# A change to a kernel

A Trainium2 kernel in raw Bass. Each change is traced through the code before it is run; then its result is given, and at the end why.

## The inputs

From the reference program:

~~~python
D_MODEL = 1024
BATCH = 1
SEQ = 1024
DEPTH = 2
GRID_W = 64
CTX_LEN = 256
N_MIXERS = 3
HEAD_DIM = 64
ROT_FREQS = HEAD_DIM // 4
ROPE_THETA = 10000.0
Q_BLOCK = 128
DIFF_HEADS = D_MODEL // (2 * HEAD_DIM)
DIFF_V_DIM = 2 * HEAD_DIM
SWA_Q_HEADS = D_MODEL // HEAD_DIM
SWA_KV_HEADS = 4
SWA_GROUP = SWA_Q_HEADS // SWA_KV_HEADS
WINDOW = 128
FOURIER_GROUPS = 4
FOURIER_GROUP_DIM = D_MODEL // FOURIER_GROUPS
N_GROUPS = 4
EXPERTS_PER_GROUP = 8
N_EXPERTS = N_GROUPS * EXPERTS_PER_GROUP
TOP_K = 2
D_EXPERT = 512
MOE_BLOCK = 128
EPS = 1e-6
NEG_INF = -1e30
kernel_name = 'hybrid_diffusion_trunk_diffattn_swa_fnet_hmoe'
_drawn_inputs = setup_inputs
def setup_inputs(seed: int = 0) -> dict:
    key = jax.random.key(seed)
    ks = iter(jax.random.split(key, 40))
    def nrm(shape, scale):
        return scale * jax.random.normal(next(ks), shape, jnp.float32)
    d = D_MODEL
    n_a = len(range(0, DEPTH, N_MIXERS))
    n_b = len(range(1, DEPTH, N_MIXERS))
    n_f = len(range(2, DEPTH, N_MIXERS))
    return {
        'x': nrm((BATCH, SEQ, d), 1.0),
        'c': nrm((BATCH, d), 1.0),
        'ctx': nrm((BATCH, CTX_LEN, d), 1.0),
        'c_ctx': nrm((d,), 1.0),
        'ada_w': nrm((DEPTH, d, 6 * d), 0.5 * d ** -0.5),
        'ada_b': nrm((DEPTH, 6 * d), 0.02),
        'norm1_g': 1.0 + nrm((DEPTH, d), 0.05),
        'norm2_g': 1.0 + nrm((DEPTH, d), 0.05),
        'a_wqkv': nrm((n_a, d, 3 * DIFF_HEADS * 2 * HEAD_DIM), d ** -0.5),
        'a_wo': nrm((n_a, DIFF_HEADS * DIFF_V_DIM, d), (DIFF_HEADS * DIFF_V_DIM) ** -0.5),
        'a_q_norm': 1.0 + nrm((n_a, HEAD_DIM), 0.05),
        'a_k_norm': 1.0 + nrm((n_a, HEAD_DIM), 0.05),
        'a_lambda_q1': nrm((n_a, HEAD_DIM), 0.1),
        'a_lambda_k1': nrm((n_a, HEAD_DIM), 0.1),
        'a_lambda_q2': nrm((n_a, HEAD_DIM), 0.1),
        'a_lambda_k2': nrm((n_a, HEAD_DIM), 0.1),
        'a_subln_g': 1.0 + nrm((n_a, DIFF_V_DIM), 0.05),
        'b_wqkv': nrm((n_b, d, (SWA_Q_HEADS + 2 * SWA_KV_HEADS) * HEAD_DIM), d ** -0.5),
        'b_wo': nrm((n_b, SWA_Q_HEADS * HEAD_DIM, d), (SWA_Q_HEADS * HEAD_DIM) ** -0.5),
        'b_q_norm': 1.0 + nrm((n_b, HEAD_DIM), 0.05),
        'b_k_norm': 1.0 + nrm((n_b, HEAD_DIM), 0.05),
        'b_sink': nrm((n_b, SWA_Q_HEADS), 0.5),
        'f_wo': nrm((n_f, d, d), d ** -0.5),
        'r_w1': nrm((DEPTH, d, N_GROUPS), d ** -0.5),
        'r_b1': nrm((DEPTH, N_GROUPS), 0.01),
        'r_w2': nrm((DEPTH, N_GROUPS, d, EXPERTS_PER_GROUP), d ** -0.5),
        'r_b2': nrm((DEPTH, N_GROUPS, EXPERTS_PER_GROUP), 0.01),
        'e_w13': nrm((DEPTH, N_EXPERTS, d, 2 * D_EXPERT), d ** -0.5),
        'e_w2': nrm((DEPTH, N_EXPERTS, D_EXPERT, d), D_EXPERT ** -0.5),
    }
def setup_inputs(seed=0):
    import zlib
    import numpy as np
    out = dict(_drawn_inputs(seed))
    spreads = {}
    factors = {'norm1_g': 4.963,
     'a_q_norm': 8.0,
     'a_k_norm': 8.0,
     'a_lambda_q1': 4.972,
     'a_lambda_q2': 8.0,
     'a_lambda_k2': 4.891,
     'a_subln_g': 3.336,
     'b_q_norm': 8.0,
     'b_k_norm': 8.0,
     'b_sink': 8.0,
     'r_b1': 8.0,
     'r_b2': 8.0}
    for name, (base, spread) in spreads.items():
        noise = np.random.default_rng([zlib.crc32(name.encode()), seed]).standard_normal(out[name].shape)
        drawn = base * np.exp(spread * noise) if base else spread * noise
        out[name] = __import__('jax').numpy.asarray(drawn.astype(out[name].dtype))
    for name, factor in factors.items():
        out[name] = (out[name] * factor).astype(out[name].dtype)
    return out
~~~

## The kernel

This version passes the check below. Parts that the changes do not touch are left out, as marked.

~~~python
import math
import concourse.bass as bass
from concourse import mybir
F32 = mybir.dt.float32
BF16 = mybir.dt.bfloat16
F32R = mybir.dt.float32r
I32 = mybir.dt.int32
ALU = mybir.AluOpType
ACT = mybir.ActivationFunctionType
AX = mybir.AxisListType.X
P = 128
D = 1024
KD = D // P
SEQ, CTX = 1024, 256
TX, TC = SEQ // P, CTX // P
TA = TX + TC
NTOK = SEQ + CTX
HALF = 512
# ... lines 19 to 35 left out
    order = [NE - len(FIXED[l]) + n for n in range(len(FIXED[l]))]
# ... lines 37 to 45 left out
    order, own = row_order(l)
# ... lines 47 to 58 left out
UNITS, FIRST, OWN = zip(*(row_plan(l) for l in range(2)))
assert all([r for r, at, size in UNITS[l][0]] == list(range(NE - len(FIXED[l]), NE)) for l in range(2))
NU = [len(units) for units in UNITS]
# ... lines 62 to 64 left out
C_ID, C_TRI, C_IOTA, C_PREV, C_NEXT = 0, 128, 256, 384, 512
# ... lines 66 to 70 left out
def build(nc, x, c, ctx, c_ctx, ada_w, ada_b, norm1_g, norm2_g, a_wqkv, a_wo, a_q_norm, a_k_norm,
# ... lines 72 to 81 left out
    y_d = dram("y_d", [2 * NTOK, D])
# ... lines 83 to 86 left out
    ident = cst[:, C_ID:C_ID + P]
# ... lines 88 to 109 left out
    wsel = sb("wsel", [P, 2, TA])
# ... lines 111 to 128 left out
    psum = nc.alloc_psum_tensor("psum", [P, 8, HALF], F32)
    def sem(name):
        return nc.alloc_semaphore(name)
    s_phase = sem("s_phase")
    phases = {}
    def phase_end(eng, drain=True):
# ... lines 135 to 137 left out
        else:
            eng.sem_inc(s_phase, 1)
# ... lines 140 to 171 left out
    def settled(eng, s, value):
        eng.wait_ge(s, value)
        if not isinstance(value, int):
            eng.sem_inc(s_settled, 1)
# ... lines 176 to 223 left out
    fxa = nc.alloc_sbuf_tensor_at("last_x", [P, 3, D], F32, offset=arena0_at + 178304 + 4 * D)
# ... lines 225 to 247 left out
        order = [(chunk, t) for chunk, section in enumerate(sections) for t in range(section[3])]
# ... lines 249 to 280 left out
    def load_qkv(sp, l, chunk):
        C = chunk + 6 * l
        sp.wait_ge(s_qwfree, C + 1)
        sp.dma_start(qw[:, C % 2], WQKV[l].rearrange("(k p) n -> p k n", p=P)[:, :, part_of(l, chunk) * HALF:(part_of(l, chunk) + 1) * HALF]).then_inc(s_qw[C % 2], 16)
# ... lines 285 to 295 left out
    def load_y(sp, t):
        tile = TILE_ORDER[1][t]
        sp.dma_start(py2[:, t % 2], y_d[tile * 2 * P:(tile + 1) * 2 * P, :].rearrange("(p c) n -> p c n", c=2)).then_inc(s_px[t % 2], 16)
    def sp_ahead(sp):
        sp.wait_ge(s_fbtab, 1)
# ... lines 301 to 344 left out
        for par in range(2):
# ... lines 346 to 367 left out
    def pe_front(pe, l):
# ... lines 369 to 379 left out
        def product(u):
# ... lines 381 to 390 left out
            if u.last:
                pe.wait_ge(s_qacc, u.U + 1)
                pe.sem_inc(s_qwfree, 1)
# ... lines 394 to 401 left out
        if l == 0:
            pe.sem_inc(s_qwfree, 2)
            pe.wait_ge(s_crow, 64)
            nc.tensor.transpose(psum[:, 0, 0:32], crow[:, :], ident[0:32, 0:32]).then_inc(s_ct, 1)
# ... lines 406 to 437 left out
    def pe_value_pairs(pe):
# ... lines 439 to 470 left out
        pe.sem_inc(s_qwfree, 2)
# ... lines 472 to 485 left out
    def act_first_loads(act):
# ... lines 487 to 492 left out
        for l in range(2):
            for j in range(4):
                act.dma_start(adab[32 * j:32 * j + 2, 3 * l:3 * l + 3], ada_b[l:l + 1, :].rearrange("o (p j n) -> j o p n", p=3, j=4)[j].broadcast_to([2, 3, HALF])).then_inc(s_adabias, 16)
    def act_put_mod(act, p):
        act.wait_ge(s_adasum, 4 * (p + 1))
        for j in range(4):
            act.dma_start(mod_d[p // 3, :, p % 3 * PASS + j * HALF:p % 3 * PASS + (j + 1) * HALF], adab[32 * j:32 * j + 2, p]).then_inc(s_adaput, 16)
    def act_front(act, l):
        units = UNIT[l]
        def weigh(t):
# ... lines 503 to 507 left out
            nc.scalar.activation(pu[:, t % 2], py2[:, t % 2, 0], ACT.Copy, scale=wsel[:, 0, tile:tile + 1]).then_inc(s_py0, 1)
        def square(t):
# ... lines 510 to 513 left out
            nc.scalar.activation(psq[:, t % 2], (pu if l else pxt0)[:, t % 2], ACT.Square, scale=1 / 32, accum_out=pss[:, t % 2:t % 2 + 1]).then_inc(s_pss, 1)
# ... lines 515 to 525 left out
        def evac(u):
# ... lines 527 to 531 left out
            nc.scalar.activation(qstg[:, u.par, 0, 0:nb], psum[:, 2 + u.par, 0:nb * P].rearrange("p (b n) -> p b n", b=nb), ACT.Copy).then_inc(s_qhi, 1)
# ... lines 533 to 539 left out
        def take(u):
            act.wait_ge(s_qacc, u.U + 1)
            if u.kind == "v":
                at = (u.chunk - 4) * HALF
                nc.scalar.activation(V[:, u.t, at:at + HALF], psum[:, u.par, :], ACT.Copy).then_inc(s_qaccfree, 1)
            if u.kind == "kv":
                nc.scalar.activation(vstg[:, u.t, :], psum[:, u.par, 256:512], ACT.Copy)
            if u.heads:
                nc.scalar.activation(qsq[:, u.par, 0:u.heads * HD], psum[:, u.par, 0:u.heads * HD], ACT.Square, scale=1 / 8).then_inc(s_qsq, 1)
        if l == 0:
            act.sem_inc(s_qaccfree, 2)
            act.sem_inc(s_qst[0], 16)
            act.sem_inc(s_qst[1], 16)
# ... lines 553 to 600 left out
    def act_value_pairs(act):
        for g, (a, b) in enumerate(PAIRS):
# ... lines 603 to 605 left out
            nc.scalar.activation(vp[:, 0], psum[:, 7 * g % 4, :], ACT.Copy).then_inc(s_vc, 1)
# ... lines 607 to 643 left out
    def dve_columns(dve, l):
        dve.wait_ge(s_colt, l + 1)
        cols = psum[:, 6 if l else 2, :].rearrange("p (b j r) -> p b j r", b=4, j=4)
# ... lines 647 to 681 left out
    def dve_front(dve, l):
# ... lines 683 to 714 left out
        def rotate(u):
# ... lines 716 to 723 left out
            dve.sem_inc(s_qaccfree, 1)
# ... lines 725 to 730 left out
        if l == 0:
# ... lines 732 to 735 left out
            dve.sem_inc(s_qtr, 2)
            dve.sem_inc(s_qev, 2)
# ... lines 738 to 779 left out
    def dve_value_pairs(dve):
        V_ = nc.vector
        def sums(g):
# ... lines 783 to 790 left out
            dve.sem_inc(s_vd, 1)
# ... lines 792 to 803 left out
        for g, (a, b) in enumerate(PAIRS):
# ... lines 805 to 808 left out
            V_.tensor_tensor(V[:, a, 0:HALF], vp[:, 0], product(1), ALU.add).then_inc(s_vd, 1)
# ... lines 810 to 819 left out
            V_.tensor_tensor(V[:, b, 0:HALF], vp[:, 2], product(4), ALU.add).then_inc(s_vd, 1)
# ... lines 821 to 825 left out
            V_.tensor_tensor(V[:, a, HALF:], vp[:, 1], product(6), ALU.add).then_inc(s_vd, 1)
            if g + 2 < len(PAIRS):
                sums(g + 2)
        dve.sem_inc(s_qaccfree, 7 * len(PAIRS))
# ... lines 830 to 859 left out
    on = A("on", [P, 2, 2, P])
# ... lines 861 to 878 left out
    def load_wo(sp, l):
        for n in range(2):
            sp.dma_start(wo[:, :, n * HALF:(n + 1) * HALF], [a_wo, b_wo][l][0, :, n * HALF:(n + 1) * HALF].rearrange("(k p) n -> p k n", p=P)).then_inc(s_pw[n], 16)
# ... lines 882 to 889 left out
    def load_head(sp, h, only=None):
        buf = (h + 1) % 2
        for part in range(2):
            for m in range(2):
                if only in (None, 2 * part + m):
                    sp.dma_start(kT[buf][64 * part:64 * part + 64, m].bitcast(F32), qk_d[KD + h, part, 64 * m:64 * m + 64, :]).then_inc(s_kq[buf], 16)
# ... lines 896 to 899 left out
    def sp_att0(sp):
# ... lines 901 to 905 left out
        sp.wait_ge(s_score, 2 * (TX + 1) * (KD - 1))
# ... lines 907 to 918 left out
        for par in range(2):
# ... lines 920 to 949 left out
    def pe_att0(pe):
        def scores(n, m):
# ... lines 952 to 959 left out
            pieces = [(t, b, 0, lo, hi) for b, (lo, hi) in enumerate(((0, 512), (512, 1024), (1024, 1280)))]
            if t == TX:
                pieces = [(u, 0, i * CTX, SEQ, NTOK) for i, u in enumerate(query_tiles(n))]
# ... lines 963 to 966 left out
        def blocks(n, lo, hi, bank):
            for b in range(lo, hi):
                ins = nc.tensor.transpose(psum[:, bank, (b - lo) * P:(b - lo + 1) * P], prob0[:, 2 * (n % 2), b * P:(b + 1) * P], ident)
            return ins
        def turn_output(n, at):
            pe.wait_ge(s_on, n + 1)
            for i in range(len(query_tiles(n))):
                ins = nc.tensor.transpose(psum[:, 6, (at + i) * P:(at + i + 1) * P], on[:, n % 2, i], ident)
# ... lines 975 to 978 left out
        for n, (h, t) in enumerate(UNITS0):
# ... lines 980 to 996 left out
            if ins is None:
                pe.sem_inc(s_turn[2], 1)
# ... lines 999 to 1014 left out
    def act_att0(act):
        def expo(n, m):
            if n >= N0:
                return
            width = NTOK if UNITS0[n][1] < TX else CTX
            act.wait_ge(s_nmax, 2 * n + m + 1)
            for i in range(len(query_tiles(n))):
                part = slice(i * width, (i + 1) * width)
# ... lines 1023 to 1025 left out
        def square(n):
            act.wait_ge(s_raw, n + 1)
            for i in range(len(query_tiles(n))):
                ins = nc.scalar.activation(osq[:, n % 2, i], raw[:, n % 2, i], ACT.Square, scale=P ** -0.5, accum_out=ssq[:, n % 2, i:i + 1])
            ins.then_inc(s_sumsq, 1)
        def put(n, at):
            h, t = UNITS0[n]
            w = len(query_tiles(n))
            return nc.scalar.activation(oT[:, h, t * P:(t + w) * P], psum[:, 6, at * P:(at + w) * P], ACT.Copy, scale=subg[:, 0:1])
        expo(0, 0)
        expo(0, 1)
        for n, (h, t) in enumerate(UNITS0):
# ... lines 1038 to 1042 left out
            nc.scalar.activation(aT0[:, n % 2, 0:4, :], psum[:, 6, 0:4 * P].rearrange("p (b n) -> p b n", n=P), ACT.Copy).then_inc(s_took[0], 1)
# ... lines 1044 to 1046 left out
            if full:
                ins = nc.scalar.activation(aT0[:, n % 2, 8:10, :], psum[:, 6, 0:2 * P].rearrange("p (b n) -> p b n", n=P), ACT.Copy)
            if n >= 2:
                ins = put(n - 2, 2)
            if ins is None:
                act.sem_inc(s_took[2], 1)
# ... lines 1053 to 1058 left out
    def dve_att0(dve):
        def peak(n, m):
# ... lines 1061 to 1063 left out
            width = NTOK if w == 1 else CTX
            dve.wait_ge(s_score, 2 * n + m + 1)
            nc.vector.reduce_max(nmax0[:, n % 2, m, 0:w], psum[:, 3 * m:3 * m + 3, :].rearrange("p b n -> p (b n)")[:, 0:w * width].rearrange("p (w n) -> p w n", w=w), AX, negate=True).then_inc(s_nmax, 1)
        def weigh(n):
# ... lines 1068 to 1073 left out
            width = NTOK if full else CTX
            for i in range(w):
                part = slice(i * width, (i + 1) * width)
# ... lines 1077 to 1086 left out
        for n, (h, t) in enumerate(UNITS0):
# ... lines 1088 to 1100 left out
    def pe_att1(pe):
        NU = len(UNITS1)
        def scores(n, m):
            if n >= NU:
# ... lines 1105 to 1121 left out
            ins = product(psum[:, 3 * m, CTX:HALF], kall[:, g, lo:lo + 2 * P], mask_h[:, int(t == 0)].rearrange("p b n -> p (b n)"))
# ... lines 1123 to 1125 left out
        def turn(n, bank, lo, hi):
            for b in range(lo, hi):
                ins = nc.tensor.transpose(psum[:, bank, (b - lo) * P:(b - lo + 1) * P], prob1[:, 2 * (n % 2) + b % 2, b // 2 * P:(b // 2 + 1) * P], ident)
# ... lines 1129 to 1132 left out
        for n, (t, j) in enumerate(UNITS1):
# ... lines 1134 to 1146 left out
            else:
                pe.sem_inc(s_turn[2], 1)
# ... lines 1149 to 1157 left out
    def act_att1(act):
        NU = len(UNITS1)
        def expo(n, m):
            if n >= NU:
# ... lines 1162 to 1174 left out
        for n, (t, j) in enumerate(UNITS1):
            act.wait_ge(s_turn[0], N0 + n + 1)
            nc.scalar.activation(aT1[:, n % 2, 0:4, :], psum[:, 6, :].rearrange("p (b n) -> p b n", n=P), ACT.Copy).then_inc(s_took[0], 1)
# ... lines 1178 to 1180 left out
            if total > 8:
                nc.scalar.activation(aT1[:, n % 2, 8:total, :], psum[:, 6, 0:(total - 8) * P].rearrange("p (b n) -> p b n", n=P), ACT.Copy).then_inc(s_took[2], 1)
            else:
                act.sem_inc(s_took[2], 1)
            expo(n + 2, 0)
    def dve_att1(dve):
        NU = len(UNITS1)
        def peak(n, m):
            if n >= NU:
# ... lines 1190 to 1195 left out
        def weigh(n):
            if n >= NU:
# ... lines 1198 to 1211 left out
        for n, (t, j) in enumerate(UNITS1):
# ... lines 1213 to 1248 left out
    R = Arena("route", arena0_at + 178304)
# ... lines 1250 to 1266 left out
    h2T = A("h2T", [P, 2, KD, P])
# ... lines 1268 to 1270 left out
    wrs = A("wrs", [P, 2, KD, NG + NE])
    wsh = A("wsh", [P, 2, KD, NG + NE])
# ... lines 1273 to 1283 left out
    def sp_post(sp, l):
        def step(t, par):
# ... lines 1286 to 1292 left out
            if isinstance(t, int) and t < 2 - l:
                for n, src in enumerate([mod_d[l, t:t + 1, 2 * D:3 * D], mod_d[l, t:t + 1, 3 * D:4 * D],
# ... lines 1295 to 1307 left out
    def pe_post(pe, l):
        def turn(T, par):
# ... lines 1310 to 1312 left out
            for k in range(KD):
                ins = nc.tensor.transpose(psum[:, 4 + k // 4, (k % 4) * P:(k % 4 + 1) * P], x1[:, par, k * P:(k + 1) * P], ident)
# ... lines 1315 to 1319 left out
        def route(t, par):
# ... lines 1321 to 1327 left out
            for k in range(KD):
                ins = nc.tensor.matmul(psum[:, 6 + par, 0:NG + NE], h2T[:, par, k, :], wrs[:, s, k, :], start=(k == 0), stop=(k == KD - 1))
            ins.then_inc(s_rl, 1)
        def step(t, par):
            T = TA * l + t
            pe.wait_ge(s_x1, T + 1)
            for n in range(2):
                if t < 2:
                    pe.wait_ge(s_pw[n], 16 * (l + 1))
                for k in range(KD):
                    if n == 0 and t and k == KD // 2:
                        turn(T - 1, 1 - par)
                    ins = nc.tensor.matmul(psum[:, 2 * par + n, :], (oT1 if l else oT)[:, k, t * P:(t + 1) * P], wo[:, k, n * HALF:(n + 1) * HALF], start=(k == 0), stop=(k == KD - 1))
# ... lines 1341 to 1346 left out
        if l == 0:
            pe.sem_inc(s_pinfree, 2)
# ... lines 1349 to 1377 left out
    def dve_fixed(dve, l):
# ... lines 1379 to 1387 left out
        for n, r in enumerate(range(NE - len(FIXED[l]), NE)):
# ... lines 1389 to 1394 left out
    def dve_post(dve, l):
# ... lines 1396 to 1399 left out
        if l == 0:
            dve.sem_inc(s_x1, 2)
            dve.sem_inc(s_rld, 2)
            dve.sem_inc(s_h2td, 1)
        dve_fixed(dve, l)
        def router_weights(s):
            col_of = lambda n: rcol[:, s, n].unsqueeze(2).broadcast_to([P, KD, NG + NE])
# ... lines 1407 to 1429 left out
        def step(t, par):
# ... lines 1431 to 1442 left out
            dve.sem_inc(s_x1, 1)
            dve.sem_inc(s_pinfree, 1)
# ... lines 1445 to 1461 left out
    def act_post(act, l):
        if l == 0:
            for s in s_x1st + s_h2st:
                act.sem_inc(s, 16)
            act.sem_inc(s_h2ta, 1)
        def lower(t, par):
            T = TA * l + t
            act.wait_ge(s_h2t, T + 1)
            nc.scalar.activation(h2T[:, par, 0:4, :], psum[:, 4, :].rearrange("p (b n) -> p b n", b=4), ACT.Copy).then_inc(s_h2ta, 1)
            act.wait_ge(s_h2, T + 1)
            act.dma_start(h2_d[ds(t * P, P), :], h2[:, par]).then_inc(s_h2st[par], 16)
        def step(t, par):
# ... lines 1474 to 1477 left out
            nc.scalar.activation((hm if l else xsq)[:, par], x1[:, par], ACT.Square, scale=1 / 32, accum_out=xss[:, par:par + 1]).then_inc(s_x1ss, 1)
# ... lines 1479 to 1487 left out
    s_fbtab = sem("s_fbtab")
    RING = 9
    M = Arena("moe")
    ring = M("ring", [P, RING, 4, D])
    after_ring = M.at
    xg = M("xg", [P, 2, D])
    xT = M("xT", [P, KD, P])
# ... lines 1495 to 1498 left out
    yof = M("yof", [P, D])
# ... lines 1500 to 1533 left out
    def dve_route(dve, l):
        nt, fb0 = TILES[l], NU[l]
        V_ = nc.vector
        L = lambda ins: dvec.link(dve, ins)
        small = slice(0, NE)
# ... lines 1539 to 1576 left out
        dve.sem_inc(s_exptab, 1)
# ... lines 1578 to 1618 left out
        rest = slice(1, NBT)
# ... lines 1620 to 1626 left out
    def dve_shares(dve, l):
# ... lines 1628 to 1636 left out
        L(V_.tensor_tensor(wsel[:, 0, 0:nt], u(1), u(0), ALU.mult))
        L(V_.tensor_tensor(wsel[:, 1, 0:nt], eexp[:, 0:nt], wsel[:, 0, 0:nt], ALU.mult))
    def dve_fallback_table(dve, l):
# ... lines 1640 to 1646 left out
        dve.sem_inc(s_fbtab, 1)
    def act_route(act, l):
# ... lines 1649 to 1652 left out
        act_take_x(act, UBASE[l] + l)
        act.wait_ge(s_rt, 2 * (l + 1))
        for q in range(2):
            ins = nc.scalar.activation(value[:, q, 0:nt, 0], onblk[:, q, 0:nt], ACT.Copy, scale=col(1 + q))
        ins.then_inc(s_rta, 1)
    def act_take_x(act, X):
        act.wait_ge(s_xt, 2 * X + 1)
        nc.scalar.activation(xT[:, 0:4, :], psum[:, 2, :].rearrange("p (b n) -> p b n", b=4), ACT.Copy).then_inc(s_xta, 1)
        act.wait_ge(s_xt, 2 * X + 2)
        nc.scalar.activation(xT[:, 4:8, :], psum[:, 3, :].rearrange("p (b n) -> p b n", b=4), ACT.Copy).then_inc(s_xtd, 1)
    def pool_route(pool, l):
        nc.gpsimd.memset(xg[:, :, :], 0.0).then_inc(s_xz, 1)
        pool.wait_ge(s_xz, l + 1)
        if l == 0:
            pool.dma_start(xg[0:16, 0, 0:P], consts[0:16, 0:P]).then_inc(s_ys[0], 16)
            pool.wait_ge(s_ys[0], 16)
    def pe_route(pe, l):
        nt, tp = TILES[l], 10 * l
        f0, nf = FIXED[l][0], len(FIXED[l])
        small = slice(0, NE)
# ... lines 1673 to 1707 left out
    s_xt, s_xta, s_xtd, s_gate, s_sil, s_hh, s_ht, s_hte, s_y0, s_ya, s_yd, s_xz = [
        sem(n) for n in ("s_xt", "s_xta", "s_xtd", "s_gate", "s_sil", "s_hh", "s_ht", "s_hte", "s_y0", "s_ya", "s_yd", "s_xz")]
    UBASE = [0, NU[0]]
# ... lines 1711 to 1720 left out
    def chunk_plan():
        plan, chunk, ready, done = [], [{}, {}], {}, {}
        steps, count = [0, 0], 0
        for l in range(2):
            for i in range(NU[l] + 1):
                new = []
                parts = [("half0", i, 0), ("up", i, 1)] + [("down", n, 2) for n in downs_at(i)]
                for what, n, piece in parts:
                    if not 0 <= n < NU[l]:
# ... lines 1730 to 1743 left out
    def sp_moe_fixed(sp, l, first, last):
        for n, r, piece in PLAN[(NU[0] + 1) * l][2][first:last]:
# ... lines 1746 to 1777 left out
    def pool_moe(pool, l):
        nu, base, xbase = NU[l], UBASE[l], UBASE[l] + l
        def gather(i):
            if i > nu:
                return
            if i >= 2:
                pool.wait_ge(s_xt, 2 * (xbase + i - 1))
            pool.indirect_dma_start(xg[:, i % 2], None, h2_d, bass.IndirectOffsetOnAxis(toktab[:, i:i + 1], 0),
                                    bounds_check=NTOK - 1, oob_is_err=False).then_inc(s_xg[i % 2], 16)
        def scatter(i):
            pool.wait_ge(s_ya, base + i + 1)
            pool.wait_ge(s_yd, base + i + 1)
            pool.indirect_dma_start(y_d, bass.IndirectOffsetOnAxis(rowtab[:, i:i + 1], 0), yo[:, i % 2], None,
                                    bounds_check=2 * NTOK - 1, oob_is_err=False).then_inc(s_ys[i % 2], 16)
        for s in s_h2st:
            pool.wait_ge(s, post_stored(l))
        pool.wait_ge(s_rtp, 10 * l + 6)
        gather(0)
        pool.wait_ge(s_rtp, 10 * l + 10)
        gather(1)
        gather(2)
        for i in range(nu):
            gather(i + 3)
            if i:
                scatter(i - 1)
        scatter(nu - 1)
        if l == 0:
# ... lines 1805 to 1811 stand in the diff
            eng.wait_ge(s_ys[par], 16 + 16 * ys_count(l, par) if par == 0 else 16 * ys_count(l, par))
    def ys_count(l, par):
        return sum((NU[n] + 1 - par) // 2 for n in range(l + 1))
    def xg_count(l, i):
        return 16 * ((NU[0] + 2 - i % 2) // 2 * l + i // 2 + 1)
    def pe_moe(pe, l):
        nu, base, xbase = NU[l], UBASE[l], UBASE[l] + l
        def turn_x(i):
            pe.wait_ge(s_xg[i % 2], xg_count(l, i))
            cols = xg[:, i % 2].rearrange("p (c k) -> p k c", k=KD)
            for half in range(2):
                for k in range(4 * half, 4 * half + 4):
                    ins = nc.tensor.transpose(psum[:, 2 + half, (k % 4) * P:(k % 4 + 1) * P], cols[:, k], ident)
                ins.then_inc(s_xt, 1)
        def columns(i):
            width = max(n for n in (1, 2, 4) if all(at % n == 0 and size % n == 0 for r, at, size in UNITS[l][i]))
            for r, at, size in UNITS[l][i]:
                for b in range(at, at + size, width):
                    yield r, slice(GRAIN * b, GRAIN * (b + width))
# ... lines 1831 to 1834 left out
        def gate_up(i, between=None):
            pe.wait_ge(s_xta, xbase + i + 1)
            pe.wait_ge(s_xtd, xbase + i + 1)
            for half in range(2):
                arrived(i, half)
                for k in range(4):
                    for bank in range(2):
                        for r, part in columns(i):
                            ins = nc.tensor.matmul(psum[part, bank, :], xT[:, 4 * half + k, part], ring[:, slot_of(CHUNK[l][r, half]), k, bank * DE:(bank + 1) * DE],
                                                   start=(half + k == 0), stop=(half == 1 and k == 3))
                        if half == 1 and k == 3 and bank == 0:
# ... lines 1846 to 1849 left out
        def down(i):
# ... lines 1851 to 1855 left out
            for h in range(2):
                for k in range(4):
                    for r, part in columns(i):
                        ins = nc.tensor.matmul(psum[part, 5 + h, :], hT2[:, k, part], ring[:, slot_of(CHUNK[l][r, 2]), k, h * HALF:(h + 1) * HALF],
                                               start=(k == 0), stop=(k == 3))
                ins.then_inc(s_used if h else s_y0, 1)
        def turn_h(i):
            pe.wait_ge(s_hh, base + i + 1)
            cols = hh[:, :].rearrange("p (c k) -> p k c", k=4)
            for k in range(4):
                ins = nc.tensor.transpose(psum[:, 4, k * P:(k + 1) * P], cols[:, k], ident)
# ... lines 1867 to 1886 left out
    def act_moe(act, l):
        nu, base, xbase = NU[l], UBASE[l], UBASE[l] + l
        def take_x(i):
            act.wait_ge(s_xt, 2 * (xbase + i) + 1)
            nc.scalar.activation(xT[:, 0:4, :], psum[:, 2, :].rearrange("p (b n) -> p b n", b=4), ACT.Copy).then_inc(s_xta, 1)
# ... lines 1892 to 1896 left out
        def take_y(i):
# ... lines 1898 to 1900 left out
            nc.scalar.activation(yo[:, i % 2, HALF:], psum[:, 6, :], ACT.Copy).then_inc(s_ya, 1)
# ... lines 1902 to 1908 left out
    def ys_need(l, i):
        before = (NU[0] + 1 - i % 2) // 2 * l + i // 2
        return 16 * before + 16 * (i % 2 == 0) if before else 0
    def dve_moe(dve, l):
        nu, base, xbase = NU[l], UBASE[l], UBASE[l] + l
        def take_x(i):
            dve.wait_ge(s_xt, 2 * (xbase + i) + 2)
            nc.vector.tensor_copy(xT[:, 4:8, :], psum[:, 3, :].rearrange("p (b n) -> p b n", b=4)).then_inc(s_xtd, 1)
# ... lines 1917 to 1923 left out
        def take_y(i):
# ... lines 1925 to 1927 left out
            if l == 0:
                nc.vector.tensor_copy(yo[:, i % 2, 0:HALF], psum[:, 5, :]).then_inc(s_yd, 1)
            else:
                dve.wait_ge(s_fg, 16)
                nc.vector.tensor_tensor(yo[:, i % 2, 0:HALF], psum[:, 5, :], fg[:, 0:HALF], ALU.mult).then_inc(s_yd, 1)
                dve.wait_ge(s_used, used_by(l, i, "down"))
                nc.vector.tensor_tensor(yo[:, i % 2, HALF:], psum[:, 6, :], fg[:, HALF:], ALU.mult).then_inc(s_ya, 1)
# ... lines 1935 to 1948 left out
    s_ox, s_ope, s_oea, s_oed, s_oys, s_oidx = [sem(n) for n in ("s_ox", "s_ope", "s_oea", "s_oed", "s_oys", "s_oidx")]
# ... lines 1950 to 1954 left out
        before = counts.get((eng, 0), 0)
# ... lines 1956 to 1960 left out
    def sp_fallback(sp, l):
        w13v = e_w13[l].rearrange("e (p k) f -> p e k f", p=P)
        w2v = e_w2[l].rearrange("e (p k) f -> p e k f", p=P)
        sp.wait_ge(s_fbtab, l + 1)
        if l == 0:
            sp.sem_inc(s_ope, 4)
        else:
            sp.dma_start(w_d.rearrange("(p q t) o -> p q (t o)", q=2, t=TX), wsel[:, :, 0:TX]).then_inc(s_fg, 16)
        def body(b, B):
            e = sp.value_load(exptab[0:1, ds(b + NE, 1)], min_val=0, max_val=NE - 1)
            settled(sp, s_ope, 4 * B + 4)
# ... lines 1972 to 1975 left out
            sp.wait_ge(s_used, FREED[CHUNKS[l] + 2 - RING])
            sp.dma_start(ring[:, fallback_slot(l, 2)].rearrange("p k f -> p (k f)"),
                         w2v[:, ds(e, 1), :, :].rearrange("p o k f -> p (o k f)")).then_inc(s_ow2, 16)
            if l:
                sp_combine(sp, b, B)
        fallback_loop(sp, l, body)
    def pool_fallback(pool, l):
        par = NU[l] % 2
        pool.wait_ge(s_xt, 2 * (UBASE[l] + NU[l] + l + 1))
        def body(b, B):
            nc.gpsimd.tensor_copy(gidx[:, :], toktab[:, ds(b + NU[l] + 1, 1)])
            nc.gpsimd.tensor_copy(sidx[:, :], rowtab[:, ds(b + NU[l], 1)]).then_inc(s_oidx, 1)
            settled(pool, s_oidx, B + 1)
            settled(pool, s_ope, 4 * B + 4)
            pool.indirect_dma_start(xg[:, par], None, h2_d, bass.IndirectOffsetOnAxis(gidx[:, :], 0),
# ... lines 1991 to 2004 stand in the diff
                settled(pool, s_oys, 16 * B + 16 * b + 32)
            else:
                settled(pool, s_oys, 16 * B + 16)
        fallback_loop(pool, l, body)
    def pe_fallback(pe, l):
        nu, base = NU[l], UBASE[l]
        par = nu % 2
        pe.wait_ge(s_xta, base + nu + l + 1)
        pe.wait_ge(s_xtd, base + nu + l + 1)
        def body(b, B):
            pe.wait_ge(s_oea, 3 * B + 3)
            pe.wait_ge(s_oed, 4 * B + 4)
            for half in range(2):
                pe.wait_ge(s_ow[half], 16 * B + 16)
                for k in range(4):
                    for bank in range(2):
# ... lines 2021 to 2037 stand in the diff
            for h in range(2):
# ... lines 2039 to 2060 stand in the diff
            dve.sem_inc(s_oed, 4)
# ... lines 2062 to 2092 stand in the diff
    fy = [nc.alloc_sbuf_tensor_at(f"last_y{n}", [P, 2, 2, D], F32, offset=arena0_at + SLOT_SIZE * slot) for n, slot in enumerate(Y_SLOTS)]
    fxb = nc.alloc_sbuf_tensor_at("last_xb", [P, 5, D], F32, offset=arena0_at + SLOT_SIZE * X_SLOT)
    A = Arena("own", arena0_at + SLOT_SIZE * OWN_SLOT + 4 * D)
    own_x = A("x", [P, D])
    own_y = A("y", [P, D])
    own_at = A("at", [P, 4], I32)
    own_f = A("f", [P, 8])
    own_w = A("w", [P, 4])
    assert A.at <= arena0_at + SLOT_SIZE * (OWN_SLOT + 1)
    def last_x(t):
# ... lines 2103 to 2110 stand in the diff
                sp.wait_ge(s_used, used_by(1, NU[1] - 1, "down"))
            sp.dma_start(last_x(t), xs_d[t * P:(t + 1) * P, :]).then_inc(s_frows, 16)
        rows_stored(sp, 1)
        settled(sp, s_oys, 16 * B + 16 * b)
# ... lines 2115 to 2132 stand in the diff
        dve.wait_ge(s_oidx, B + 1)
        V_.tensor_scalar(own_at[:, 1:2], sidx[:, :], 1, None, ALU.arith_shift_right)
        V_.tensor_scalar(own_at[:, 2:3], sidx[:, :], 8, None, ALU.arith_shift_right)
        V_.tensor_copy(row, sidx[:, :]).then_inc(s_fm, 1)
        dve.wait_ge(s_fm, LINKS * b + 1)
        V_.tensor_copy(own_f[:, 1:3], own_at[:, 1:3]).then_inc(s_fm, 1)
        dve.wait_ge(s_fm, LINKS * b + 2)
        V_.tensor_scalar(other, token, 4.0, 1.0, ALU.mult, ALU.add)
        V_.tensor_scalar(place, token, 2.0 * TX, None, ALU.mult)
        V_.scalar_tensor_tensor(second, token, -2.0, row, ALU.mult, ALU.add).then_inc(s_fm, 1)
        dve.wait_ge(s_fm, LINKS * b + 3)
        V_.tensor_tensor(other, other, row, ALU.subtract)
        V_.scalar_tensor_tensor(place, tile, 1.0 - 2.0 * TX * P, place, ALU.mult, ALU.add)
        V_.tensor_scalar(first, second, -1.0, 1.0, ALU.mult, ALU.add).then_inc(s_fm, 1)
        dve.wait_ge(s_fm, LINKS * b + 4)
        V_.tensor_copy(own_at[:, 0:1], other)
        V_.tensor_copy(own_at[:, 3:4], place).then_inc(s_fm, 1)
    def dve_own_shares(dve, b):
        V_ = nc.vector
        second, first = own_f[:, 5:6], own_f[:, 6:7]
        mine, others = own_w[:, 2:3], own_w[:, 3:4]
        dve.wait_ge(s_fix, 64 * b + 64)
        V_.tensor_tensor(mine, own_w[:, 1:2], second, ALU.mult)
        V_.tensor_tensor(others, own_w[:, 1:2], first, ALU.mult).then_inc(s_fm, 1)
        dve.wait_ge(s_fm, LINKS * b + 7)
        V_.scalar_tensor_tensor(mine, own_w[:, 0:1], first, mine, ALU.mult, ALU.add)
        V_.scalar_tensor_tensor(others, own_w[:, 0:1], second, others, ALU.mult, ALU.add).then_inc(s_fm, 1)
# ... lines 2160 to 2186 stand in the diff
        def _(sp):
            for l in range(2):
                for part in (sp_front, sp_att, sp_post):
                    part(sp, l)
                    phase_end(sp)
                sp_moe(sp, l)
                if l == 0:
                    sp_ahead(sp)
                    phase_end(sp)
        @block.gpsimd
        def _(pool):
            for l in range(2):
                for part in (pool_front, pool_att, pool_post):
                    part(pool, l)
                    phase_end(pool)
                pool_route(pool, l)
# ... lines 2203 to 2238 left out
def constants():
# ... lines 2240 to 2252 left out
    full_c = np.ones((NTOK, 2, 2, freqs), np.float32)
    full_s = np.zeros((NTOK, 2, 2, freqs), np.float32)
# ... lines 2255 to 2285 left out
~~~

## The check

Each version is built for the chip and then run in the instruction-level simulator with its race detector on. The run must end, and the outputs must be finite and agree with the reference within bounds. A version can fail by a data race, a semaphore race, a deadlock, NaN or inf, wrong values, a read of memory that it has not written, or a refusal by the build. The simulator fills memory that was never written with NaN and refuses most reads of bytes that still belong to an earlier tile. The race detector takes semaphore waits and drains, with what follows from them, as order. Queue order serves between TensorE's matmuls and transposes, except in the row-tile case below; on another engine it does not order a compute instruction's write after an earlier compute instruction's read, whatever the distance. It also counts as data races, when nothing orders them, two engines on one PSUM bank and 32-partition quadrant, reads included; two matmuls from different row tiles of one tiling mode into one bank and quadrant; and two Pool instructions in which different Q7 cores both read or both write the same 16 partitions, the cores being counted from each operand's start partition. A wait on an engine's compute instruction covers its earlier compute instructions. Most reads of SBUF or PSUM bytes last written under another tensor's name are refused, padding included.

## Change 1, to the kernel above

~~~diff
--- before.py
+++ after.py
@@ -1805,7 +1805,6 @@
             pool_fallback(pool, l)
             rows_stored(pool, l)
         else:
-            rows_stored(pool, l)
             pool_fallback(pool, l)
     def rows_stored(eng, l):
         for par in range(2):
@@ -1991,14 +1990,14 @@
                                     bounds_check=NTOK - 1, oob_is_err=False).then_inc(s_ox, 16)
             if l:
                 pool_own_rows(pool, b)
-                pool_add_rows(pool, b)
-            settled(pool, s_oea, 3 * B + 6)
+                settled(pool, s_fx, (len(BY_DVE) + 1) * b + 2)
+            else:
+                settled(pool, s_oea, 3 * B + 6)
             settled(pool, s_oed, 4 * B + 8)
-            if l:
-                settled(pool, s_fx, (TX + 1) * b + TX + 1)
             pool.indirect_dma_start(y_d, bass.IndirectOffsetOnAxis(sidx[:, :], 0), yof[:, :], None,
                                     bounds_check=2 * NTOK - 1, oob_is_err=False).then_inc(s_oys, 16)
             if l:
+                settled(pool, s_oea, 3 * B + 6)
                 settled(pool, s_frows, 32 * TX * b + 32 * TX)
                 pool.indirect_dma_start(out.rearrange("o n d -> (o n) d"), bass.IndirectOffsetOnAxis(own_at[:, 1:2], 0), own_x[:, :], None,
                                         bounds_check=SEQ - 1, oob_is_err=False).then_inc(s_oys, 16)
@@ -2021,17 +2020,14 @@
                         ins = nc.tensor.matmul(psum[:, bank, :], xT[:, 4 * half + k, :], ring[:, fallback_slot(l, half), k, bank * DE:(bank + 1) * DE],
                                                start=(half + k == 0), stop=(half == 1 and k == 3))
             ins.then_inc(s_ope, 1)
-            pe.wait_ge(s_ox, 16 * B + 16)
-            cols = xg[:, par].rearrange("p (c k) -> p k c", k=KD)
-            for k in range(KD):
-                ins = nc.tensor.transpose(psum[:, 2 + k // 4, (k % 4) * P:(k % 4 + 1) * P], cols[:, k], ident)
-            ins.then_inc(s_ope, 1)
+            if l == 0:
+                turn_next(B)
             pe.wait_ge(s_oed, 4 * B + 5)
             hcols = hh[:, :].rearrange("p (c k) -> p k c", k=4)
             for k in range(4):
                 ins = nc.tensor.transpose(psum[:, 4, k * P:(k + 1) * P], hcols[:, k], ident)
             ins.then_inc(s_ope, 1)
-            pe.wait_ge(s_oed, 4 * B + 7)
+            pe.wait_ge(s_oed, 4 * B + 7 - l)
             pe.wait_ge(s_ow2, 16 * B + 16)
             pe.wait_ge(s_ya, base + nu)
             pe.wait_ge(s_yd, base + nu)
@@ -2039,22 +2035,34 @@
                 for k in range(4):
                     ins = nc.tensor.matmul(psum[:, 5 + h, :], hT2[:, k, :], ring[:, fallback_slot(l, 2), k, h * HALF:(h + 1) * HALF], start=(k == 0), stop=(k == 3))
             ins.then_inc(s_ope, 1)
+            if l:
+                turn_next(B)
+                pe_combine(pe, b)
+        def turn_next(B):
+            pe.wait_ge(s_ox, 16 * B + 16)
+            cols = xg[:, par].rearrange("p (c k) -> p k c", k=KD)
+            for k in range(KD):
+                ins = nc.tensor.transpose(psum[:, 2 + k // 4, (k % 4) * P:(k % 4 + 1) * P], cols[:, k], ident)
+            ins.then_inc(s_ope, 1)
         fallback_loop(pe, l, body)
     def act_fallback(act, l):
         if l == 0:
             act.sem_inc(s_oea, 3)
+        else:
+            act_shares(act)
         def body(b, B):
             act.wait_ge(s_ope, 4 * B + 5)
             nc.scalar.activation(sg[:, :], psum[:, 0, :], ACT.Silu).then_inc(s_oea, 1)
+            if l:
+                act.wait_ge(s_ope, 4 * B + 8)
+                nc.scalar.activation(xT[:, :, :], psum[:, 2:4, :].rearrange("p c (b n) -> p (c b) n", b=4), ACT.Copy).then_inc(s_oea, 1)
+                act_take_rows(act, b)
+                act.sem_inc(s_oea, 1)
+                return
             act.wait_ge(s_ope, 4 * B + 6)
             nc.scalar.activation(xT[:, 0:4, :], psum[:, 2, :].rearrange("p (b n) -> p b n", b=4), ACT.Copy).then_inc(s_oea, 1)
-            if l:
-                act_scale_rows(act, b)
             act.wait_ge(s_ope, 4 * B + 8)
-            if l == 0:
-                nc.scalar.activation(yof[:, HALF:], psum[:, 6, :], ACT.Copy).then_inc(s_oea, 1)
-            else:
-                act.sem_inc(s_oea, 1)
+            nc.scalar.activation(yof[:, HALF:], psum[:, 6, :], ACT.Copy).then_inc(s_oea, 1)
         fallback_loop(act, l, body)
     def dve_fallback(dve, l):
         if l == 0:
@@ -2062,31 +2070,31 @@
         def body(b, B):
             if l:
                 dve_own_index(dve, b, B)
-                dve_combine(dve, b, 0)
             dve.wait_ge(s_oea, 3 * B + 4)
             nc.vector.tensor_tensor(hh[:, :], psum[:, 1, :], sg[:, :], ALU.mult).then_inc(s_oed, 1)
-            dve.wait_ge(s_ope, 4 * B + 6)
-            nc.vector.tensor_copy(xT[:, 4:8, :], psum[:, 3, :].rearrange("p (b n) -> p b n", b=4)).then_inc(s_oed, 1)
-            dve.wait_ge(s_ope, 4 * B + 7)
+            if l == 0:
+                dve.wait_ge(s_ope, 4 * B + 6)
+                nc.vector.tensor_copy(xT[:, 4:8, :], psum[:, 3, :].rearrange("p (b n) -> p b n", b=4)).then_inc(s_oed, 1)
+            dve.wait_ge(s_ope, 4 * B + 7 - l)
             nc.vector.tensor_copy(hT2[:, :, :], psum[:, 4, :].rearrange("p (b n) -> p b n", b=4)).then_inc(s_oed, 1)
             if l:
-                dve_own_shares(dve, b)
-                for t in range(1, OWN_AT):
-                    dve_combine(dve, b, t)
-            dve.wait_ge(s_ope, 4 * B + 8)
+                dve_combine(dve, b, BY_DVE[0])
+            dve.wait_ge(s_ope, 4 * B + 8 - l)
             if l == 0:
                 nc.vector.tensor_copy(yof[:, 0:HALF], psum[:, 5, :]).then_inc(s_oed, 1)
             else:
                 nc.vector.tensor_tensor(yof[:, :], psum[:, 5:7, :].rearrange("p b n -> p (b n)"), fg[:, :], ALU.mult).then_inc(s_oed, 1)
+                dve_own_shares(dve, b)
                 dve_own_rows(dve, b, B)
-                for t in range(OWN_AT, TX):
+                for t in BY_DVE[1:]:
                     dve_combine(dve, b, t)
         fallback_loop(dve, l, body)
     s_frows, s_fyin = sem("s_frows"), [sem(f"s_fyin{n}") for n in range(TX)]
-    s_fw, s_fadd = sem("s_fw"), sem("s_fadd")
+    s_fe, s_fpe, s_fw = sem("s_fe"), sem("s_fpe"), sem("s_fw")
     s_fix, s_fm, s_fx = sem("s_fix"), sem("s_fm"), sem("s_fx")
-    HELPED = [2, 4, 6]
-    OWN_AT, LINKS = 5, 8 + TX - len(HELPED)
+    BY_PE, BANKS = [1, 3, 5], [0, 1, 4, 7]
+    BY_DVE = [t for t in range(TX) if t not in BY_PE]
+    LINKS = 8 + len(BY_DVE)
     SLOT_SIZE = 4 * 4 * D
     Y_SLOTS, X_SLOT, OWN_SLOT = [0, 1, 2, 6], 4, 5
     assert not {fallback_slot(1, part) for part in range(3)} & {X_SLOT, OWN_SLOT, *Y_SLOTS}
@@ -2103,8 +2111,13 @@
         return fxa[:, t] if t < 3 else fxb[:, t - 3]
     def last_y(t, q):
         return fy[t // 2][:, t % 2, q]
-    def combined(b, t):
-        return (TX + 1) * b + t + 1 + int(t >= OWN_AT)
+    def share_of(n, q):
+        return xg[:, 1 - NU[1] % 2, (2 * n + q) * P:(2 * n + q + 1) * P]
+    def wait_combined(sp, b, t):
+        if t in BY_PE:
+            settled(sp, s_fe, 2 * len(BY_PE) * b + 2 * BY_PE.index(t) + 2)
+        else:
+            settled(sp, s_fx, (len(BY_DVE) + 1) * b + BY_DVE.index(t) + (2 if t else 1))
     def sp_combine(sp, b, B):
         for t in range(TX):
             if t == 3:
@@ -2115,18 +2128,19 @@
         for t in range(TX):
             sp.dma_start(fy[t // 2][:, t % 2], y_d[t * 2 * P:(t + 1) * 2 * P, :].rearrange("(p c) n -> p c n", c=2)).then_inc(s_fyin[t], 16)
         for t in range(TX):
-            settled(sp, s_fx, combined(b, t))
+            wait_combined(sp, b, t)
             sp.dma_start(out[0, t * P:(t + 1) * P, :], last_y(t, 0)).then_inc(s_frows, 16)
     def pool_own_rows(pool, b):
         pool.wait_ge(s_fg, 32)
         settled(pool, s_fm, LINKS * b + 5)
         pool.indirect_dma_start(own_x[:, :], None, xs_d, bass.IndirectOffsetOnAxis(own_at[:, 1:2], 0),
                                 bounds_check=NTOK - 1, oob_is_err=False).then_inc(s_fix, 16)
-        pool.indirect_dma_start(own_y[:, :], None, y_d, bass.IndirectOffsetOnAxis(own_at[:, 0:1], 0),
-                                bounds_check=2 * NTOK - 1, oob_is_err=False).then_inc(s_fix, 16)
         for q in range(2):
             pool.indirect_dma_start(own_w[:, q:q + 1], None, w_d, bass.IndirectOffsetOnAxis(own_at[:, 3:4], 0), element_offset=TX * q,
                                     bounds_check=2 * SEQ - 1, oob_is_err=False).then_inc(s_fix, 16)
+        rows_stored(pool, 1)
+        pool.indirect_dma_start(own_y[:, :], None, y_d, bass.IndirectOffsetOnAxis(own_at[:, 0:1], 0),
+                                bounds_check=2 * NTOK - 1, oob_is_err=False).then_inc(s_fix, 16)
     def dve_own_index(dve, b, B):
         V_ = nc.vector
         row, token, tile, other, place, second, first = [own_f[:, n:n + 1] for n in range(7)]
@@ -2160,27 +2174,45 @@
         dve.wait_ge(s_fm, LINKS * b + 8)
         V_.scalar_tensor_tensor(own_x[:, :], own_y[:, :], others, own_x[:, :], ALU.mult, ALU.add).then_inc(s_fm, 1)
     def dve_own_rows(dve, b, B):
-        dve.wait_ge(s_oed, 4 * B + 8)
+        dve.wait_ge(s_fm, LINKS * b + 9)
+        dve.wait_ge(s_oed, 4 * B + 7)
+        dve.sem_inc(s_oed, 1)
         nc.vector.scalar_tensor_tensor(own_x[:, :], yof[:, :], own_w[:, 2:3], own_x[:, :], ALU.mult, ALU.add).then_inc(s_fx, 1)
-    def act_scale_rows(act, b):
-        for t in HELPED:
-            act.wait_ge(s_fyin[t], 16 * b + 16)
-            nc.scalar.activation(last_y(t, 0), last_y(t, 0), ACT.Copy, scale=wsel[:, 0, t:t + 1]).then_inc(s_fw, 1)
-    def pool_add_rows(pool, b):
-        settled(pool, s_frows, 32 * TX * b + 16 * TX)
-        for n, t in enumerate(HELPED):
-            settled(pool, s_fw, len(HELPED) * b + n + 1)
-            nc.gpsimd.tensor_tensor(last_y(t, 0), last_y(t, 0), last_x(t), ALU.add).then_inc(s_fadd, 1)
+    def act_shares(act):
+        act.wait_ge(s_xt, 2 * (UBASE[1] + NU[1] + 1))
+        act.wait_ge(s_fbtab, 2)
+        for n, t in enumerate(BY_PE):
+            for q in range(2):
+                nc.scalar.activation(share_of(n, q), ident, ACT.Copy, scale=wsel[:, q, t:t + 1]).then_inc(s_fw, 1)
+    def pe_combine(pe, b):
+        halves = 2 * len(BY_PE)
+        pe.wait_ge(s_fw, halves)
+        pe.wait_ge(s_frows, 32 * TX * b + 16 * TX)
+        for n, t in enumerate(BY_PE):
+            pe.wait_ge(s_fyin[t], 16 * b + 16)
+            for h in range(2):
+                cols = slice(h * HALF, (h + 1) * HALF)
+                bank = BANKS[(2 * n + h) % 4]
+                if 2 * n + h >= 4:
+                    pe.wait_ge(s_fe, halves * b + 2 * n + h - 3)
+                nc.tensor.matmul(psum[:, bank, :], share_of(n, 0), last_y(t, 0)[:, cols], start=True, stop=False)
+                nc.tensor.matmul(psum[:, bank, :], share_of(n, 1), last_y(t, 1)[:, cols], start=False, stop=False)
+                nc.tensor.matmul(psum[:, bank, :], ident, last_x(t)[:, cols], start=False, stop=True).then_inc(s_fpe, 1)
+    def act_take_rows(act, b):
+        halves = 2 * len(BY_PE)
+        for n, t in enumerate(BY_PE):
+            for h in range(2):
+                act.wait_ge(s_fpe, halves * b + 2 * n + h + 1)
+                nc.scalar.activation(last_y(t, 0)[:, h * HALF:(h + 1) * HALF], psum[:, BANKS[(2 * n + h) % 4], :], ACT.Copy).then_inc(s_fe, 1)
+        act.wait_ge(s_fe, halves * b + halves)
     def dve_combine(dve, b, t):
         u = last_y(t, 0)
-        if t in HELPED:
-            dve.wait_ge(s_fadd, len(HELPED) * b + HELPED.index(t) + 1)
-        else:
-            if t == 0:
-                dve.wait_ge(s_frows, 32 * TX * b + 16 * TX)
-            dve.wait_ge(s_fyin[t], 16 * b + 16)
-            nc.vector.scalar_tensor_tensor(u, u, wsel[:, 0, t:t + 1], last_x(t), ALU.mult, ALU.add).then_inc(s_fm, 1)
-            dve.wait_ge(s_fm, LINKS * b + (9 + t - sum(h < t for h in HELPED) if t else 6))
+        n = BY_DVE.index(t)
+        if n == 0:
+            dve.wait_ge(s_frows, 32 * TX * b + 16 * TX)
+        dve.wait_ge(s_fyin[t], 16 * b + 16)
+        nc.vector.scalar_tensor_tensor(u, u, wsel[:, 0, t:t + 1], last_x(t), ALU.mult, ALU.add).then_inc(s_fm, 1)
+        dve.wait_ge(s_fm, LINKS * b + (9 + n if n else 6))
         nc.vector.scalar_tensor_tensor(u, last_y(t, 1), wsel[:, 1, t:t + 1], u, ALU.mult, ALU.add).then_inc(s_fx, 1)
     with nc.Block() as block:
         @block.sync
~~~

### Trace

1. Hunks in order.
 - `pool_route` tail: `rows_stored(pool, 1)` leaves its place before `pool_fallback` (s_ys).
 - Pool body, l=1: `pool_add_rows` goes. The wait on `s_fx` falls from `(TX + 1) * b + TX + 1` to `(len(BY_DVE) + 1) * b + 2`, and the `s_oea` wait moves behind the y_d scatter.
 - PE body, l=1: `turn_next` (banks 2, 3) moves behind the down product, then comes `pe_combine` (banks 0, 1, 4, 7).
 - ACT body: whole xT from banks 2:4, `act_take_rows`, `act_shares` into xg.
 - DVE body: new s_ope/s_oed numbers and a new combine order.
 - Tables: BY_PE, BANKS, LINKS, `wait_combined`.
 - `pool_own_rows`: own_y is gathered last, behind `rows_stored`.
 - `dve_own_rows`, `act_shares`, `pe_combine`, `dve_combine`: waits on or increments of s_fm, s_fw, s_fe, s_fpe.

2. s_ope and s_oed at l=1. PE increments s_ope after gate/up (4B+5), h transposes (4B+6), down (4B+7) and turn_next (4B+8). DVE waits 4B+6 for hT2 and 4B+7 for yof; ACT waits 4B+5 and 4B+8. These match. DVE increments s_oed for hh (4B+5), hT2 (4B+6) and yof (4B+7), then `sem_inc` (4B+8) behind its own wait at 4B+7. PE waits 4B+5, then `4 * B + 7 - l` = 4B+6. The numbers agree.

3. s_oea: silu gives 3B+4, xT 3B+5, `sem_inc` 3B+6. Could the bare increment overtake the xT write? `act_take_rows` ends with `act.wait_ge(s_fe, halves * b + halves)`, a wait on a later ACT instruction that covers xT. PE's next trip waits at that level before reading xT or rewriting banks 0 to 3. Closed.

4. s_fm and s_fx. BY_DVE = [0, 2, 4, 6, 7], LINKS = 13. The index part gives 5, combine 0 gives 6, shares give 7 and 8, the own_x/own_y step gives 9, and the four remaining combines give 10 to 13. Their waits are 9+n for n = 1..4, so 10 to 13. s_fx: combine 0 is 1, own rows 2, tile 2 is 3, tile 7 is 6; per trip 6. `wait_combined` asks 1, 3, 4, 5, 6. All agree, the second trip starting from 6 and 13.

5. PE banks: halves 0..5 use 0, 1, 4, 7, 0, 1. Half 4 waits s_fe 6b+1 and half 5 waits 6b+2. Bank 0's silu and bank 1's hh read precede through s_oed 4B+5; bank 4's hT2 read precedes through 4B+6. Bank 7's last earlier reader stands in left-out lines. Each half is 512 fp32, one bank, with `start=True` on its first matmul only and one group per bank. No PSUM fault is visible.

6. Who writes the shares? `share_of` uses `xg[:, 1 - NU[1] % 2]`, columns up to 768 of 1024, under the name xg. The last gather there is nu-1, whose turn ends at s_xt = 2*(UBASE[1]+NU[1]+1), exactly the ACT wait. gather(nu) and the fallback gather use the other half. wsel stands behind s_fbtab 2, the level SP waits for before storing wsel. PE waits s_fw 6. Closed.

7. Could a matmul spread NaN from a stale y_d row through 0*NaN? The block's own rows are not yet stored when last_y is loaded. Layer 0 stored both rows of all tokens in the same y_d, so they hold finite stale numbers. A zero of the diagonal removes them from other rows, and own_x replaces the affected rows. No NaN follows.

8. last_x and last_y on PE: s_frows 128 at b=0 requires all eight x loads, since the out stores that also increment it need s_fx or s_fe, which come after that wait on DVE or PE. ACT writes a half of last_y only after s_fpe. The next trip's x loads are issued after SP's waits for every tile. Clean.

9. The removed pool `rows_stored`: own_x lies in ring slot 5. Is the slot free when own_x is gathered? The gather waits s_fm 5 from DVE, and DVE earlier waited `s_used, used_by(l, i, "down")` for every unit. own_y comes behind `rows_stored` in its new place. s_fix 64 covers all four gathers. Closed.

10. The lowered wait before the y_d scatter. SP issues `sp.dma_start(fy[t // 2][:, t % 2], y_d[t * 2 * P:(t + 1) * 2 * P, :]...)` for t = 0..7, reading y_d rows 0 to 2047. Pool then writes y_d at `sidx`. Before the change, `s_fx` at 8+1 = 9 meant every combine, hence s_fyin[0..7], had finished. Now, at b=0, Pool waits s_fx 2 and s_oed 4B+8. s_fx 1 is combine 0, behind s_fyin[0] only. s_fx 2 is own rows, behind s_fm 9, s_fix 64 and s_oed 4B+7. What follows from s_oed 4B+7: s_ope 4B+7, the down product. PE's waits on s_fyin[1], [3], [5] come in `pe_combine`, after that increment. DVE's waits on s_fyin[2], [4], [6], [7] come after own rows.

11. Could another Pool wait close it? s_fg, s_fm 5, s_ys, s_oidx and s_ope say nothing of y loads 1 to 7. The `s_oea` wait, which would bring PE tiles 1, 3, 5, now follows the scatter, and so does `s_frows` 32*TX. Does load 0 speak for loads 1 to 7 on the same SP queue? The Trainium skill's page "DMA: Bandwidth & Descriptors" says completion is not FIFO per issuing engine and that only a completion semaphore orders DMAs; Pool's is moreover another queue. The read of y_d and the scatter into it are therefore unordered.

12. Do the bytes meet? The unit scatters i-1 and i are also not ordered with each other, on separate semaphores, so the check probably takes the actual rows. A fallback block with at least one real layer-1 row writes a row below 2048. If that row is in tiles 1 to 7, SP's unfinished load reads it. A block holding only out-of-range padding writes nothing. The lines filling rowtab are left out, so occupancy on this input stays open. The values would hardly suffer, because own_x replaces those rows.

13. Forecast: every counter examined agrees and no cycle appears. The fault met is the y_d scatter against SP's loads of tiles 1 to 7, left unordered by the reduced s_fx wait. It is a race whenever the block has real rows in those tiles, and the doubt that remains is whether it has any.

Verdict before the run: it fails with a data race (chance of passing: 35 in 100).

### Result

The version failed with a data race.

~~~text
RaceCondition: Single-core race (core 0)
WRITE(y_d) without proper synchronization with prior op READ(y_d) that updates s_fyin3 to 16, but this WRITE only waited on s_fyin3 >= 0. Both are SDMA packets (numbered per (queue, engine) ring, over the whole run, in the order their producers registered them): prior is packets on HWDGE queue of SP (qSPDynamicHW) engines 0,1,2,3,4,5,6,7,8,9,10,11,12,13,14,15 (#474 on engine 0); current is packet #94 on SWDGE queue 0 (qPoolDynamic) engine 0: different DMA queues, and nothing but a waited semaphore orders packets across queues. Remedy: wait the earlier DMA's semaphore before issuing the later o [cut]
Prior Instruction I-2646 :  SP DMACopy out=[dt.float32@last_y1_181_set+2048:[[4096, 128], [1, 2048]]] in=[dt.float32@y_d_set+786432:[[2048, 128], [1, 2048]]] queue=qSPDynamicHW mode=Copy oob_is_err=True cce_op=AluOpType.bypass single_packet=False ant_dge_precooked=True  update:S[s_fyin3]+=16
Current Instruction I-4754 :  PL DMACopy out=[dt.float32@y_d_set:[[1024, 2560], [1, 1024]]] in=[dt.float32@moe_yof_149_set:[[1024, 128], [1, 1024]], dt.int32@moe_sidx_151_set:[[1, 128], [1, 1]], R[Pool_val_2559_4752]] queue=qPoolDynamic mode=Copy oob_is_err=False cce_op=AluOpType.bypass single_packet=False ant_dge_precooked=False  update:S[s_oys]+=16
~~~

## Trying a fix

Step 10 found it: the message's prior read is SP's y load behind `s_fyin3`, its current write Pool's `yof` scatter, which had waited only for `s_fyin3` >= 0. Pool must itself wait on loads 1 to 7; `s_fx` at 2 already covers load 0. The message's remedy is cut.

~~~diff
--- before.py
+++ after.py
@@ -1992,4 +1992,6 @@
                 pool_own_rows(pool, b)
                 settled(pool, s_fx, (len(BY_DVE) + 1) * b + 2)
+                for t in range(1, TX):
+                    settled(pool, s_fyin[t], 16 * b + 16)
             else:
                 settled(pool, s_oea, 3 * B + 6)
~~~

Every load of `y_d` in the trip now completes before Pool issues the scatter. SP issues those loads after waits on the previous trip's `s_oys` and on stored rows, so no cycle arises. The next trip's increments follow Pool's scatter through `s_oys`, so the counts stay safe. The early scatter still skips the remaining combines. What remains is a second fault in left-out lines, such as the earlier readers of bank 7, or in the extra increments of `s_settled`. Chance of passing: 83 in 100.

The patched version passed the check.

The run confirms that waiting for loads 1 to 7 before the `yof` scatter removes the reported race, and that neither risk named in the forecast showed up. The patched version was not run on a chip. The patch cures the fault. The try is too strict where it says that Pool must itself wait on loads 1 to 7: a wait on later work that follows those loads, as the old `s_fx` wait did, would order the scatter too. The patch gives up overlapping the scatter with the late y loads; Pool still does not wait for the remaining combines, which run as before.

## Why change 1 failed

Here nothing but a waited completion semaphore orders these two DMAs, SP's load and Pool's scatter, on different queues; the rule comes from the message and from the Trainium skill's DMA page. Before the change, one wait on all combines stood for every y load. On a chip the order is equally absent, but `own_x` is stored over the affected output rows after `s_frows` reaches `32 * TX`, so whether an output would suffer is unclear; not run.

The trace in hindsight. The forecast of the trace was right; steps 10 and 11 decided it. Step 1 misplaces its first hunk: the removed `rows_stored(pool, l)` stood at the end of `pool_moe`, not of `pool_route`; nothing later rests on that name. Step 12 leaves occupancy open, since the lines that fill rowtab are left out, and guesses that the check "probably takes the actual rows". The message prints the scatter's destination as the full pattern `[[1024, 2560], [1, 1024]]`, all 2560 rows of y_d; that is the operand as declared and does not show which rows the check compared. The race report settles that this check counts the pair as a race. Step 5 left bank 7's earlier reader to left-out lines; the patched version passes with the same banks.

To carry over. When a wait before a DMA write is lowered or moved, list every earlier DMA that reads or writes the same bytes and find, for each, the completion wait that still reaches the issuing engine, including those that only came through the work of another engine. Within one ring, that is one queue of one DMA engine, a write after an earlier read is ordered without such a wait.
